# A change to a kernel

A Trainium2 kernel in raw Bass. Each change is traced through the code before it is run; then its result is given, and at the end why.

## The inputs

From the reference program:

~~~python
D_MODEL = 1024
BATCH = 1
SEQ = 256
DEPTH = 2
N_MIXERS = 2
N_EVEN = (DEPTH + 1) // 2
N_ODD = DEPTH // 2
N_MOD = 6
POOL_WINDOWS = (2, 4, 8, 16)
N_POOL_GROUPS = len(POOL_WINDOWS)
POOL_GROUP_DIM = D_MODEL // N_POOL_GROUPS
N_HEADS = 8
HEAD_DIM = D_MODEL // (2 * N_HEADS)
V_HEAD_DIM = 2 * HEAD_DIM
LAMBDA_VEC_INIT_STD = 0.1
N_BUCKETS = 32
MAX_DISTANCE = 128
Q_BLOCK = 128
D_FF = ((8 * D_MODEL // 3 + 255) // 256) * 256
N_EXPERTS = 8
TOP_K = 2
D_FF_EXPERT = 7 * D_MODEL // 2
EPS = 1e-6
kernel_name = "hybrid_pool_diffattn_moe_trunk"
_drawn_inputs = setup_inputs
def setup_inputs(seed: int = 0) -> dict:
    key = jax.random.key(seed)
    ks = jax.random.split(key, 17)
    f32 = jnp.float32
    D = D_MODEL
    nrm = lambda k, shape, fan_in: jax.random.normal(k, shape, f32) * (fan_in ** -0.5)
    return {
        "x": jax.random.normal(ks[0], (BATCH, SEQ, D), f32),
        "c": jax.random.normal(ks[1], (BATCH, D), f32),
        "w_mod": nrm(ks[2], (DEPTH, D, N_MOD * D), D) * 0.5,
        "b_mod": 0.01 * jax.random.normal(ks[3], (DEPTH, N_MOD * D), f32),
        "norm_g": 1.0 + 0.05 * jax.random.normal(ks[4], (DEPTH, 4, D), f32),
        "pool_w": nrm(ks[5], (N_EVEN, N_POOL_GROUPS, POOL_GROUP_DIM, POOL_GROUP_DIM), POOL_GROUP_DIM),
        "pool_scale": 1.0 + 0.1 * jax.random.normal(ks[6], (N_EVEN, D), f32),
        "w_qkv": nrm(ks[7], (N_ODD, D, 3 * D), D),
        "w_o": nrm(ks[8], (N_ODD, D, D), D),
        "subln_g": 1.0 + 0.05 * jax.random.normal(ks[9], (N_ODD, V_HEAD_DIM), f32),
        "lambda_vecs": LAMBDA_VEC_INIT_STD * jax.random.normal(ks[10], (N_ODD, 4, HEAD_DIM), f32),
        "rel_bias": 0.5 * jax.random.normal(ks[11], (N_BUCKETS, N_HEADS), f32),
        "ffn_w_gu": nrm(ks[12], (N_EVEN, D, 2 * D_FF), D),
        "ffn_w_down": nrm(ks[13], (N_EVEN, D_FF, D), D_FF),
        "w_router": nrm(ks[14], (N_ODD, D, N_EXPERTS), D),
        "moe_w_gu": nrm(ks[15], (N_ODD, N_EXPERTS, D, 2 * D_FF_EXPERT), D),
        "moe_w_down": nrm(ks[16], (N_ODD, N_EXPERTS, D_FF_EXPERT, D), D_FF_EXPERT),
    }
def setup_inputs(seed=0):
    import zlib
    import numpy as np
    out = dict(_drawn_inputs(seed))
    spreads = {}
    factors = {}
    for name, (base, spread) in spreads.items():
        noise = np.random.default_rng([zlib.crc32(name.encode()), seed]).standard_normal(out[name].shape)
        drawn = base * np.exp(spread * noise) if base else spread * noise
        out[name] = __import__('jax').numpy.asarray(drawn.astype(out[name].dtype))
    for name, factor in factors.items():
        out[name] = (out[name] * factor).astype(out[name].dtype)
    return out
~~~

## The kernel

This version passes the check below. Parts that the changes do not touch are left out, as marked.

~~~python
import math
from contextlib import ExitStack
import numpy as np
import concourse.bass as bass
from concourse import mybir
from concourse.alu_op_type import AluOpType as ALU
ACT = mybir.ActivationFunctionType
AX_X = mybir.AxisListType.X
F32 = mybir.dt.float32
F32R = mybir.dt.float32r
BF16 = mybir.dt.bfloat16
I32 = mybir.dt.int32
U32 = mybir.dt.uint32
P = 128
D = 1024
S = 256
T = S // P
KC = D // P
EPS = 1e-6
N_MOD = 6
WINDOWS = (2, 4, 8, 16)
NH = 8
HD = 64
N_BUCKETS = 32
MAX_DISTANCE = 128
FF = 2816
NE = 8
FE = 3584
LAMBDA_INIT = 0.8 - 0.6 * math.exp(-0.3 * 1)
NEG = -3.0e38
RAW = 6
SPL = 3
UNIT = 2048
FC = 256
NCF = FF // FC
NCE = FE // FC
MOD_UNITS = N_MOD * KC // 2
R_FFN, Q_FFN = MOD_UNITS, 0
MOD_STEPS = MOD_UNITS // 3
R_QKV, Q_QKV = R_FFN + 3 * NCF + MOD_UNITS, Q_FFN + 3 * NCF
R_WO, Q_WO = R_QKV + 12, Q_QKV + 12
R_MOE, Q_MOE = R_WO + 4, Q_WO + 4
EXPERT_UNITS = 3 * NCE
assert EXPERT_UNITS % RAW == 0 and EXPERT_UNITS % SPL == 0 and MOD_UNITS % RAW == 0
ROW = [[0, 1, 2, 3, 4, 5], [6, 0, 1, 2, 3, 4]]
# ... lines 46 to 70 left out
def build_trunk(nc, x, c, w_mod, b_mod, norm_g, pool_w, pool_scale, w_qkv, w_o, subln_g, lambda_vecs,
                rel_bias, ffn_w_gu, ffn_w_down, w_router, moe_w_gu, moe_w_down,
                consts_in, pool_in, onehot_in, out):
    bias_dram = nc.dram_tensor("bias_by_distance", (NH, S + P), F32, kind="Internal").ap()
    with ExitStack() as ctx:
        def sb(name, shape, dt=F32):
            return ctx.enter_context(nc.sbuf_tensor(name, shape, dt))
        def sem(name):
            return ctx.enter_context(nc.semaphore(name))
# ... lines 80 to 84 left out
        hs = sb("hs", [P, T, D])
        thi = sb("thi", [P, UNIT], F32R)
        tlo = sb("tlo", [P, UNIT], F32R)
# ... lines 88 to 92 left out
        tmp = sb("tmp", [P, 2304])
# ... lines 94 to 98 left out
        ss = sb("ss", [P, 16])
        rstd = sb("rstd", [P, 16])
        minus_half = sb("minus_half", [P, 16])
        lam = sb("lam", [P, 4])
        stat = sb("stat", [P, 2, 3, 4])
        oss = sb("oss", [P, T, NH])
        posm = sb("posm", [P, T, NE])
        gates = sb("gates", [P, T, NE])
        flag = sb("flag", [P, 1], I32)
        ident, ones, before, slots, reverse = (consts[:, i, :] for i in range(5))
        thi3 = thi[:, :].rearrange("p (k s) -> p k s", k=KC)
        tlo3 = tlo[:, :].rearrange("p (k s) -> p k s", k=KC)
        ghi = thi[:, 0:D].rearrange("p (k s) -> p k s", k=KC)
# ... lines 112 to 123 left out
        moe_out = scr[:, 2048:4096].rearrange("p (t d) -> p t d", t=T)
        y_e = scr[:, 4096:5120]
# ... lines 126 to 131 left out
        sel = tmp[:, 1024:1280].rearrange("p (t s) -> p t s", t=T)
        selg = tmp[:, 1280:1536].rearrange("p (t s) -> p t s", t=T)
        selg_t = tmp[:, 1536:1792]
# ... lines 135 to 139 left out
        mask = rt[:, 96:112].rearrange("p (t e) -> p t e", t=T)
# ... lines 141 to 144 left out
        ps = ctx.enter_context(nc.psum_tensor("ps", [P, 8, 512], F32))
        def bank(b, n=512):
            return ps[:, b, 0:n]
        raw_loaded = [sem(f"raw_loaded{i}") for i in range(RAW)]
        hi_ready = sem("hi_ready")
        unit_done = sem("unit_done")
        unit_used = sem("unit_used")
# ... lines 152 to 209 left out
        e2_ready = sem("e2_ready")
        mask_ready = sem("mask_ready")
        pos_ps = sem("pos_ps")
        route_ready = sem("route_ready")
        over_ready = sem("over_ready")
        sel_ready = sem("sel_ready")
        selt_ps = sem("selt_ps")
        selt_ready = sem("selt_ready")
        g_ps = sem("g_ps")
        g_hi = sem("g_hi")
        g_lo = sem("g_lo")
        e_sg = sem("e_sg")
        e_act = sem("e_act")
# ... lines 223 to 225 left out
        y_ready = sem("y_ready")
        scat_ps = sem("scat_ps")
        scat_done = sem("scat_done")
# ... lines 229 to 231 left out
        def _(sp):
            def load(r, rounds, halves):
                if r >= RAW:
                    sp.wait_ge(unit_done, r - RAW + 1 + rounds * RAW)
                dst = raw[:, r % RAW, :]
                for view, src in halves(dst):
                    sp.dma_start(view, src).then_inc(raw_loaded[r % RAW], 16)
            def mod_unit(l, pair, g):
                def halves(dst):
                    for kk in range(2):
                        yield (dst[:, kk * D:(kk + 1) * D],
                               w_mod[l].rearrange("(p k) f -> p k f", k=KC)[:, pair * 2 + kk, g * D:(g + 1) * D])
                return halves
            def gu_unit(w, width, chunk, kh):
                def halves(dst):
                    v = dst.rearrange("p (k g j) -> p k g j", k=4, g=2)
                    src = w.rearrange("(k p) f -> p k f", p=P)
                    for g in range(2):
                        yield v[:, :, g, :], src[:, kh * 4:kh * 4 + 4, bass.ds(chunk * FC + g * width, FC)]
                return halves
            def down_unit(w, chunk):
                def halves(dst):
                    for j in range(2):
                        yield dst[:, j * D:(j + 1) * D], w[bass.ds((chunk * 2 + j) * P, P), :]
                return halves
            def col_unit(w, col, kh):
                def halves(dst):
                    v = dst.rearrange("p (k j) -> p k j", k=4)
                    src = w.rearrange("(k p) f -> p k f", p=P)
                    for i in range(2):
                        yield v[:, 2 * i:2 * i + 2, :], src[:, kh * 4 + 2 * i:kh * 4 + 2 * i + 2, col:col + 512]
                return halves
# ... lines 264 to 293 left out
            def experts(ps_no):
                base = R_MOE + ps_no * NE * EXPERT_UNITS
                with sp.Fori(0, NE) as e:
                    gu, dn, eo = moe_w_gu[0, e], moe_w_down[0, e], e * (EXPERT_UNITS // RAW)
                    for s in range(2):
                        load(base + 2 * s, eo, gu_unit(gu, FE, s, 0))
                        load(base + 2 * s + 1, eo, gu_unit(gu, FE, s, 1))
                    with sp.Fori(0, (NCE - 2) // 2) as it:
                        for st in range(2):
                            r, ro = base + 4 + 3 * st, eo + it
                            load(r, ro, gu_unit(gu, FE, it * 2 + st + 2, 0))
                            load(r + 1, ro, gu_unit(gu, FE, it * 2 + st + 2, 1))
                            load(r + 2, ro, down_unit(dn, it * 2 + st))
                    load(base + 40, eo, down_unit(dn, NCE - 2))
                    load(base + 41, eo, down_unit(dn, NCE - 1))
# ... lines 309 to 333 left out
            def next_gain(i):
                l, j = divmod(i - 1, 4)
                pool.wait_ge(row_done, 6 * l + (1, 2, 4, 5)[j] + 1)
                pool.dma_start(gain[:, :], norm_g[i // 4, i % 4, :].partition_broadcast(P)).then_inc(gain_loaded, 16)
            pool.memset(minus_half[:, :], -0.5).then_inc(half_ready, 1)
            pool.wait_ge(half_ready, 1)
            def inverse_roots(i, col):
                for t in range(T):
                    cc = 4 * i + col + t
                    pool.wait_ge(ms_ready, cc + 1)
                    pool.tensor_tensor(rstd[:, cc:cc + 1], ss[:, cc:cc + 1], minus_half[:, 0:1], ALU.pow).then_inc(rstd_ready, 1)
# ... lines 345 to 375 left out
        def _(act):
            def high(r, q, rounds=0, qo=0):
                act.wait_ge(raw_loaded[r % RAW], 32 * (r // RAW + 1) + 32 * rounds)
                if q >= SPL - 1:
                    act.wait_ge(unit_used, max(q - SPL + 1, 1) + qo)
                act.activation(whi[:, q % SPL, :], raw[:, r % RAW, :], ACT.Copy).then_inc(hi_ready, 1)
            def square_x(i):
                for t in range(T):
                    if i == 0:
                        act.wait_ge(x_loaded, 16)
                    else:
                        act.wait_ge(x_done, T * (i - 1) + t + 1)
                    act.activation(hs[:, t, :], xs[:, t, :], ACT.Square,
                                   accum_out=ss[:, 4 * i + t:4 * i + t + 1]).then_inc(ss_ready, 1)
            def high_transposed(i):
                for b in range(4):
                    act.wait_ge(ht_ps, 4 * (i - 1) + b + 1)
                    act.activation(thi[:, 512 * b:512 * b + 512], bank(b), ACT.Copy).then_inc(ht_hi, 1)
            def square_y_psum(i, q_end):
                act.wait_ge(unit_used, q_end)
                for t in range(T):
                    act.activation(ysb[:, t, :].rearrange("p (h d) -> p h d", h=2), ps[:, 4 + 2 * t:6 + 2 * t, :],
                                   ACT.Square, accum_out=ss[:, 4 * i + 2 + t:4 * i + 3 + t]).then_inc(ss_ready, 1)
# ... lines 399 to 413 left out
            def ffn_act(s, it=0):
                act.wait_ge(unit_used, 3 * s + 2 + it * 6)
                b = 2 * (s % 2)
                act.activation(sg.rearrange("p (j s) -> p j s", j=2), ps[:, b:b + 2, 0:FC], ACT.Silu).then_inc(f_sg, 1)
                act.wait_ge(f_act, s + 1 + it * 2)
                act.activation(ahi[:, :], actf, ACT.Copy).then_inc(f_ahi, 1)
            def ffn_step(s, r, mod, it=0):
                q = 2 + 3 * s
                high(r, q, it * 2, it * 6)
                high(r + 1, q + 1, it * 2, it * 6)
                ffn_act(s, it)
                high(r + (5 if mod else 2), q + 2, it * 2, it * 6)
# ... lines 426 to 437 left out
            for b in range(4):
                act.wait_ge(bias_ps, b + 1)
                act.copy(bias_t[:, 2 * b:2 * b + 2, :], bank(b).rearrange("p (h k) -> p h k", h=2)).then_inc(bias_ready, 1)
            def qkv_out(g):
                act.wait_ge(unit_used, Q_QKV + 2 * g + 2)
                src = ps[:, 4 + 2 * (g % 2):6 + 2 * (g % 2), :]
                if g < 4:
                    dst = qk_t[:, 4 * g:4 * g + 4, :].rearrange("p (b m) s -> p b (m s)", b=2)
                else:
                    dst = vs[:, :, (g - 4) * 512:(g - 3) * 512]
                act.copy(dst, src).then_inc(qkv_ready, 1)
            for g in range(1, 6):
                high(R_QKV + 2 * g, Q_QKV + 2 * g)
# ... lines 451 to 453 left out
            def exps(h):
                act.wait_ge(sc_max, h + 1)
                p = h % 2
                for cc in range(2):
                    for t in range(T):
                        k0, k1 = (0, P) if t == 0 else (P, P + S)
                        act.activation(att_s[p][:, cc, k0:k1], att_s[p][:, cc, k0:k1], ACT.Exp, scale=HD ** -0.5,
                                       bias=stat[:, p, 0, 2 * cc + t:2 * cc + t + 1],
                                       accum_out=stat[:, p, 1, 2 * cc + t:2 * cc + t + 1]).then_inc(sc_exp, 1)
            def at_copy(h):
                act.wait_ge(at_ps, h + 1)
                act.copy(att_at[h % 2], bank(4 + h % 2, 384)).then_inc(at_ready, 1)
            def o_copy(h):
                act.wait_ge(o_ps, h + 1)
                act.copy(hs[:, :, h * P:h * P + P], bank(6 + h % 2, S).rearrange("p (t e) -> p t e", t=T)).then_inc(o_ready, 1)
            exps(0)
            for h in range(NH):
# ... lines 471 to 478 left out
            for b in range(4):
                act.wait_ge(ot_ps, b + 1)
                act.activation(thi[:, 512 * b:512 * b + 512], bank(b), ACT.Copy).then_inc(ot_hi, 1)
            high(R_WO + 3, Q_WO + 3)
            square_y_psum(2, Q_MOE)
            square_x(3)
            for b in range(4):
                act.wait_ge(ht_ps, 4 * 2 + b + 1)
                act.copy(ht32[:, 2 * b:2 * b + 2, :], bank(b).rearrange("p (k s) -> p k s", k=2)).then_inc(ht32_ready, 1)
            act.wait_ge(top_ready, 1)
            act.activation(w2[:, 0:2], diff, ACT.Exp).then_inc(e2_ready, 1)
            def experts(ps_no):
                r0, q0, j0 = (R_MOE + ps_no * NE * EXPERT_UNITS, Q_MOE + ps_no * NE * EXPERT_UNITS, ps_no * NE)
                with act.Fori(0, NE) as e:
                    j, ro, qo = e + j0, e * (EXPERT_UNITS // RAW), e * EXPERT_UNITS
                    def silu_gate(s, it=0):
                        used = 2 if s == 0 else 3 * s + s % 2
                        act.wait_ge(unit_used, q0 + used + qo + it * 6)
                        act.activation(sg[:, 0:FC], bank(s % 2)[:, 0:FC], ACT.Silu).then_inc(e_sg, 1)
                    def act_high(s, so=0):
                        act.wait_ge(e_at, j * NCE + s + 1 + so)
                        act.activation(ahi[:, (s % 2) * FC:(s % 2) * FC + FC], bank(2 + s % 2, FC), ACT.Copy).then_inc(e_ahi, 1)
                    for u in range(3):
                        high(r0 + u, q0 + u, ro, qo)
                    act.wait_ge(selt_ps, j + 1)
                    act.copy(selg_t, bank(3, S)).then_inc(selt_ready, 1)
                    for b in range(2):
                        act.wait_ge(g_ps, 2 * j + b + 1)
                        act.activation(thi[:, 512 * b:512 * b + 512], bank(6 + b), ACT.Copy).then_inc(g_hi, 1)
                    high(r0 + 3, q0 + 3, ro, qo)
                    silu_gate(0)
                    with act.Fori(0, (NCE - 2) // 2) as it:
                        for st in range(2):
                            u = 4 + 3 * st
                            high(r0 + u, q0 + u, ro + it, qo + it * 6)
                            high(r0 + u + 1, q0 + u + 1, ro + it, qo + it * 6)
                            act_high(st, it * 2)
                            silu_gate(st + 1, it)
                            high(r0 + u + 2, q0 + u + 2, ro + it, qo + it * 6)
                    act_high(NCE - 2)
                    silu_gate(NCE - 1)
                    high(r0 + 40, q0 + 40, ro, qo)
                    act_high(NCE - 1)
                    high(r0 + 41, q0 + 41, ro, qo)
                    act.wait_ge(unit_used, q0 + EXPERT_UNITS + qo)
                    for b in range(2):
                        act.copy(y_e[:, 512 * b:512 * b + 512], bank(4 + b)).then_inc(y_ready, 1)
            experts(0)
            act.wait_ge(route_ready, 1)
            over = act.value_load(flag[0:1, 0:1], min_val=0, max_val=1)
            with act.If(over > 0):
                experts(1)
        @block.vector
        def _(dve):
            links = [0]
            def link(ins):
                links[0] += 1
                ins.then_inc(link_s, 1)
                dve.wait_ge(link_s, links[0])
            def low(r, q, rounds=0, qo=0):
                dve.wait_ge(hi_ready, q + 1 + qo)
                dve.tensor_tensor(wlo[:, q % SPL, :], raw[:, r % RAW, :], whi[:, q % SPL, :].bitcast(F32),
                                  ALU.subtract).then_inc(unit_done, 1)
            def low_from(dst, src, hi_part, sem_out):
                dve.tensor_tensor(dst, src, hi_part.bitcast(F32), ALU.subtract).then_inc(sem_out, 1)
            def gemv_step(r, row_slots, cols, n, prev, rounds=0, no=0, ro=0):
                for kk in range(2):
                    for u in range(3):
                        if kk == 0:
                            dve.wait_ge(raw_loaded[(r + u) % RAW], 32 * ((r + u) // RAW + 1) + 32 * rounds)
                            if prev is not None:
                                dve.wait_ge(unit_done, prev + u + 1 + ro)
                        else:
                            dve.wait_ge(gemv, 3 * n + u + 1 + no)
                        row = rows[:, row_slots[u], :]
                        dve.scalar_tensor_tensor(row, raw[:, (r + u) % RAW, kk * D:kk * D + D], cols[kk], row,
                                                 ALU.mult, ALU.add).then_inc(unit_done if kk else gemv, 1)
            def finish_rows(l, groups):
                for g in groups:
# ... lines 558 to 567 left out
                    elif g % 3 == 1:
                        dve.scalar_tensor_tensor(row, src, 1.0, gv, ALU.add, ALU.mult).then_inc(row_done, 1)
                    else:
                        dve.tensor_tensor(row, src, gv, ALU.mult).then_inc(row_done, 1)
            def inverse_root(i, t, col):
                dve.wait_ge(ss_ready, 4 * i + col + 1)
                cc = 4 * i + col
                dve.tensor_scalar(ss[:, cc:cc + 1], ss[:, cc:cc + 1], 1.0 / D, EPS, ALU.mult, ALU.add).then_inc(ms_ready, 1)
                dve.wait_ge(rstd_ready, cc + 1)
                return rstd[:, cc:cc + 1]
            def modulated(i):
                l, g = divmod(i, 2)
                dve.wait_ge(row_done, 6 * l + 3 * g + 2)
                for t in range(T):
                    rs = inverse_root(i, t, t)
                    link(dve.scalar_tensor_tensor(hs[:, t, :], xs[:, t, :], rs, rows[:, ROW[l][3 * g + 1], :], ALU.mult, ALU.mult))
                    dve.tensor_tensor(hs[:, t, :], hs[:, t, :], rows[:, ROW[l][3 * g], :], ALU.add).then_inc(h_ready, 1)
            def residual(i, y_of):
                l, g = divmod(i, 2)
                dve.wait_ge(row_done, 6 * l + 3 * g + 3)
                for t in range(T):
                    rs = inverse_root(i, t, 2 + t)
                    y = y_of(t)
                    dst, gv = ysb[:, t, :], rows[:, ROW[l][3 * g + 2], :]
                    if len(y.shape) == 3:
                        dst, gv = (v.rearrange("p (h d) -> p h d", h=2) for v in (dst, gv))
                    link(dve.scalar_tensor_tensor(dst, y, rs, gv, ALU.mult, ALU.mult))
                    dve.tensor_tensor(xs[:, t, :], xs[:, t, :], ysb[:, t, :], ALU.add).then_inc(x_done, 1)
            def low_transposed(i):
                for b in range(4):
                    dve.wait_ge(ht_hi, 4 * (i - 1) + b + 1)
                    low_from(tlo[:, 512 * b:512 * b + 512], bank(b), thi[:, 512 * b:512 * b + 512], ht_lo)
# ... lines 600 to 636 left out
            def ffn_act(s, so=0):
                dve.wait_ge(f_sg, s + 1 + so)
                b = 2 * (s % 2)
                dve.tensor_tensor(actf.rearrange("p (j s) -> p j s", j=2), sg.rearrange("p (j s) -> p j s", j=2),
                                  ps[:, b:b + 2, FC:2 * FC], ALU.mult).then_inc(f_act, 1)
                dve.wait_ge(f_ahi, s + 1 + so)
                low_from(alo[:, :], actf, ahi[:, :], f_alo)
# ... lines 644 to 673 left out
            def row_max(h):
                dve.wait_ge(sc_ps, h + 1)
                p = h % 2
                for cc in range(2):
                    for t in range(T):
                        k0, k1 = (0, P) if t == 0 else (P, P + S)
                        ins = dve.tensor_tensor_reduce(att_s[p][:, cc, k0:k1], ps[:, 2 * p + cc, k0:k1],
                                                       bias_t[:, h, P:S] if t == 0 else bias_t[:, h, :], 1.0, NEG,
                                                       ALU.add, ALU.max, stat[:, p, 0, 2 * cc + t:2 * cc + t + 1])
                link(ins)
                dve.tensor_scalar(stat[:, p, 0, :], stat[:, p, 0, :], -HD ** -0.5, None, ALU.mult).then_inc(sc_max, 1)
# ... lines 685 to 705 left out
            for t in range(T):
                link(dve.tensor_tensor(ysb[:, t, :], hs[:, t, :], hs[:, t, :], ALU.mult))
                link(dve.tensor_reduce(oss[:, t, :], ysb[:, t, :].rearrange("p (h e) -> p h e", h=NH), AX_X, ALU.add))
            dve.tensor_scalar(oss[:, :, :], oss[:, :, :], 1.0 / P, EPS, ALU.mult, ALU.add).then_inc(oms_ready, 1)
            dve.wait_ge(orstd_ready, 1)
            for t in range(T):
                o = hs[:, t, :].rearrange("p (h e) -> p h e", h=NH)
                link(dve.tensor_tensor(o, o, oss[:, t, :].unsqueeze(2).broadcast_to([P, NH, P]), ALU.mult))
                dve.tensor_tensor(o, o, subln[:, :].unsqueeze(1).broadcast_to([P, NH, P]), ALU.mult).then_inc(on_ready, 1)
            for u in range(3):
                low(R_WO + u, Q_WO + u)
# ... lines 717 to 735 left out
            link(ins)
            dve.tensor_tensor(mask, oh[0], oh[1], ALU.add).then_inc(mask_ready, 1)
            dve.wait_ge(e2_ready, 1)
            link(dve.tensor_scalar(w2[:, 2:4], w2[:, 0:2], 1.0, None, ALU.add))
            link(dve.reciprocal(w2[:, 4:6], w2[:, 2:4]))
            link(dve.tensor_tensor(w2[:, 6:8], w2[:, 4:6], w2[:, 0:2], ALU.mult))
            for t in range(T):
                link(dve.tensor_scalar(gates[:, t, :], oh[0][:, t, :], w2[:, 4 + t:5 + t], None, ALU.mult))
                link(dve.scalar_tensor_tensor(gates[:, t, :], oh[1][:, t, :], w2[:, 6 + t:7 + t], gates[:, t, :], ALU.mult, ALU.add))
            dve.wait_ge(pos_ps, 1)
            link(dve.scalar_tensor_tensor(posm[:, :, :], bank(5, 16).rearrange("p (t e) -> p t e", t=T), 1.0, mask, ALU.add, ALU.mult))
            link(dve.tensor_scalar(posm[:, :, :], posm[:, :, :], -1.0, None, ALU.add))
            link(dve.tensor_reduce(cnt[:, 0:1], ps[:, 5, 16:24], AX_X, ALU.max))
            link(dve.tensor_scalar(cnt[:, 1:2], cnt[:, 0:1], float(P), None, ALU.is_gt))
            link(dve.memset(moe_out, 0.0))
            dve.tensor_copy(flag[:, :], cnt[:, 1:2]).then_inc(route_ready, 1)
            def experts(ps_no):
                r0, q0, j0 = (R_MOE + ps_no * NE * EXPERT_UNITS, Q_MOE + ps_no * NE * EXPERT_UNITS, ps_no * NE)
                with dve.Fori(0, NE) as e:
                    j, ro, qo = e + j0, e * (EXPERT_UNITS // RAW), e * EXPERT_UNITS
                    def times_up(s, so=0):
                        dve.wait_ge(e_sg, j * NCE + s + 1 + so)
                        dve.tensor_tensor(actf[:, 0:FC], sg[:, 0:FC], bank(s % 2)[:, FC:2 * FC], ALU.mult).then_inc(e_act, 1)
                    def act_low(s, so=0):
                        dve.wait_ge(e_ahi, j * NCE + s + 1 + so)
                        a = (s % 2) * FC
                        low_from(alo[:, a:a + FC], bank(2 + s % 2, FC), ahi[:, a:a + FC], e_alo)
                    for t in range(T):
                        dve.tensor_scalar(sel[:, t, :], slots, posm[:, t, bass.ds(e, 1)], None, ALU.is_equal).then_inc(sel_ready, 1)
                        dve.tensor_scalar(selg[:, t, :], slots, posm[:, t, bass.ds(e, 1)], gates[:, t, bass.ds(e, 1)],
                                          ALU.is_equal, ALU.mult).then_inc(sel_ready, 1)
                    for u in range(3):
                        low(r0 + u, q0 + u, ro, qo)
                    for b in range(2):
                        dve.wait_ge(g_hi, 2 * j + b + 1)
                        low_from(tlo[:, 512 * b:512 * b + 512], bank(6 + b), thi[:, 512 * b:512 * b + 512], g_lo)
                    low(r0 + 3, q0 + 3, ro, qo)
                    times_up(0)
                    with dve.Fori(0, (NCE - 2) // 2) as it:
                        for st in range(2):
                            u = 4 + 3 * st
                            low(r0 + u, q0 + u, ro + it, qo + it * 6)
                            low(r0 + u + 1, q0 + u + 1, ro + it, qo + it * 6)
                            act_low(st, it * 2)
                            times_up(st + 1, it * 2)
                            low(r0 + u + 2, q0 + u + 2, ro + it, qo + it * 6)
                    act_low(NCE - 2)
                    times_up(NCE - 1)
                    low(r0 + 40, q0 + 40, ro, qo)
                    act_low(NCE - 1)
                    low(r0 + 41, q0 + 41, ro, qo)
                    for t in range(T):
                        for half in range(2):
                            n = 2 * t + half
                            dve.wait_ge(scat_ps, 4 * j + n + 1)
                            dst = moe_out[:, t, half * 512:half * 512 + 512]
                            dve.tensor_tensor(dst, dst, bank(6 + half), ALU.add).then_inc(scat_done, 1)
                dve.wait_ge(scat_done, 4 * (j0 + NE))
            dve.wait_ge(route_ready, 1)
            experts(0)
            over = dve.value_load(flag[0:1, 0:1], min_val=0, max_val=1)
            with dve.If(over > 0):
                link_less = dve.tensor_scalar(posm[:, :, :], posm[:, :, :], float(-P), None, ALU.add)
                link_less.then_inc(over_ready, 1)
                dve.wait_ge(over_ready, 1)
                experts(1)
            for t in range(T):
                dve.tensor_tensor_reduce(ysb[:, t, :], moe_out[:, t, :], moe_out[:, t, :], 1.0, 0.0,
                                         ALU.mult, ALU.add, ss[:, 14 + t:15 + t]).then_inc(ss_ready, 1)
            residual(3, lambda t: moe_out[:, t, :])
        @block.tensor
        def _(pe):
            def row_sum(l, g):
                n = 6 * l + g
                b = 6 if l == 0 else 2 * (g % 2)
                if n % 6 >= (1 if l == 0 else 2):
                    pe.wait_ge(row_done, n - (0 if l == 0 else 1))
                for h in range(2):
                    mm = pe.matmul(bank(b + h), ones, rows[:, ROW[l][g], h * 512:h * 512 + 512], start=True, stop=True)
                mm.then_inc(row_ps, 1)
            def transposes(done):
                for b in range(4):
                    for k in (2 * b, 2 * b + 1):
                        for t in range(T):
                            c0 = (k % 2) * S + t * P
                            mm = pe.transpose(ps[:, b, c0:c0 + P], hs[:, t, k * P:k * P + P], ident)
                    mm.then_inc(done, 1)
            def three(out, a_hi, a_lo, b_hi, b_lo, start, stop, check):
                pe.matmul(out, a_hi, b_hi, start=start, stop=False, skip_group_check=check)
                pe.matmul(out, a_hi, b_lo, start=False, stop=False, skip_group_check=check)
                return pe.matmul(out, a_lo, b_hi, start=False, stop=stop, skip_group_check=check)
            def zero_bank(b):
                for h in range(4):
                    pe.matmul(ps[:, b, h * P:h * P + P], zeros[:, :], zeros[:, :], start=(h == 0), stop=False,
                              skip_group_check=True)
            pe.wait_ge(consts_loaded, 16)
            pe.wait_ge(small_loaded, 80)
            pe.matmul(ps[0:NH, 5, 0:S], relb, onehot, start=True, stop=True).then_inc(dist_ps, 1)
            pe.wait_ge(unit_done, 12)
            for g in range(3):
# ... lines 836 to 884 left out
            def ffn_down(s, r, q, it=0, last=False):
                pe.wait_ge(f_alo, s + 1 + it * 2)
                pe.wait_ge(unit_done, r + 1 + it * 12)
                sl = q % SPL
                for jj in range(2):
                    for t in range(T):
                        a = slice(jj * S + t * P, jj * S + t * P + P)
                        for half in range(2):
                            w = slice(jj * D + half * 512, jj * D + half * 512 + 512)
                            mm = three(bank(4 + 2 * t + half), ahi[:, a], alo[:, a], whi[:, sl, w], wlo[:, sl, w],
                                       False, last and jj == 1, True)
                mm.then_inc(unit_used, 1)
# ... lines 897 to 945 left out
            def scores(h):
                if h >= 2:
                    pe.wait_ge(sc_max, h - 1)
                for cc in range(2):
                    rows_c = slice(cc * HD, cc * HD + HD)
                    b = 2 * (h % 2) + cc
                    pe.matmul(ps[:, b, 0:P], qk_t[rows_c, h, 0:P], qk_t[rows_c, NH + h, 0:P], start=True, stop=True)
                    mm = pe.matmul(ps[:, b, P:P + S], qk_t[rows_c, h, P:S], qk_t[rows_c, NH + h, :], start=True, stop=True)
                mm.then_inc(sc_ps, 1)
            def values(h):
                pe.wait_ge(at_ready, h + 1)
                if h >= 2:
                    pe.wait_ge(o_ready, h - 1)
                b, at, cols = 6 + h % 2, att_at[h % 2], slice(h * P, h * P + P)
                pe.matmul(ps[:, b, 0:P], at[:, 0:P], vs[:, 0, cols], start=True, stop=True)
                pe.matmul(ps[:, b, P:S], at[:, P:2 * P], vs[:, 0, cols], start=True, stop=False)
                pe.matmul(ps[:, b, P:S], at[:, 2 * P:3 * P], vs[:, 1, cols], start=False, stop=True).then_inc(o_ps, 1)
            scores(0)
            for h in range(NH):
# ... lines 965 to 976 left out
            for half in range(2):
                for kh in range(2):
                    r, q = R_WO + 2 * half + kh, Q_WO + 2 * half + kh
                    pe.wait_ge(unit_done, r + 1)
                    for kk in range(4):
                        k, w = 4 * kh + kk, slice(kk * 512, kk * 512 + 512)
                        for t in range(T):
                            mm = three(bank(4 + 2 * t + half), thi3[:, k, t * P:t * P + P], tlo3[:, k, t * P:t * P + P],
                                       whi[:, q % SPL, w], wlo[:, q % SPL, w], k == 0, k == KC - 1, False)
                    mm.then_inc(unit_used, 1)
            pe.wait_ge(h_ready, 4 * T)
            transposes(ht_ps)
# ... lines 989 to 996 left out
            pe.matmul(ps[:, 5, NE:2 * NE], ones, mask[:, 0, :], start=True, stop=False)
            pe.matmul(ps[:, 5, NE:2 * NE], before, mask[:, 1, :], start=False, stop=True)
            pe.matmul(ps[:, 5, 2 * NE:3 * NE], ones, mask[:, 0, :], start=True, stop=False)
            pe.matmul(ps[:, 5, 2 * NE:3 * NE], ones, mask[:, 1, :], start=False, stop=True).then_inc(pos_ps, 1)
            def experts(ps_no):
                r0, q0, j0 = (R_MOE + ps_no * NE * EXPERT_UNITS, Q_MOE + ps_no * NE * EXPERT_UNITS, ps_no * NE)
                with pe.Fori(0, NE) as e:
                    j, ro = e + j0, e * EXPERT_UNITS
                    def gate_up(s, u, it=0):
                        for kh in range(2):
                            pe.wait_ge(unit_done, r0 + u + kh + 1 + ro + it * 6)
                            sl = (q0 + u + kh) % SPL
                            for kk in range(4):
                                k, w = 4 * kh + kk, slice(kk * 512, kk * 512 + 512)
                                mm = three(bank(s % 2), ghi[:, k, :], glo[:, k, :], whi[:, sl, w], wlo[:, sl, w],
                                           k == 0, k == KC - 1, False)
                            mm.then_inc(unit_used, 1)
                    def turn(s, it=0):
                        pe.wait_ge(e_act, j * NCE + s + 1 + it * 2)
                        for jj in range(2):
                            mm = pe.transpose(ps[:, 2 + s % 2, jj * P:jj * P + P], actf[:, jj * P:jj * P + P], ident)
                        mm.then_inc(e_at, 1)
                    def down(s, u, it=0, last=False):
                        pe.wait_ge(e_alo, j * NCE + s + 1 + it * 2)
                        pe.wait_ge(unit_done, r0 + u + 1 + ro + it * 6)
                        sl = (q0 + u) % SPL
                        for jj in range(2):
                            a = slice((s % 2) * FC + jj * P, (s % 2) * FC + jj * P + P)
                            for half in range(2):
                                w = slice(jj * D + half * 512, jj * D + half * 512 + 512)
                                mm = three(bank(4 + half), ahi[:, a], alo[:, a], whi[:, sl, w], wlo[:, sl, w],
                                           False, last and jj == 1, True)
                        mm.then_inc(unit_used, 1)
                    pe.wait_ge(sel_ready, 4 * j + 4)
                    for t in range(T):
                        mm = pe.transpose(ps[:, 3, t * P:t * P + P], selg[:, t, :], ident)
                    mm.then_inc(selt_ps, 1)
                    for b in range(2):
                        for k in range(4 * b, 4 * b + 4):
                            for t in range(T):
                                mm = pe.matmul(ps[:, 6 + b, (k % 4) * P:(k % 4) * P + P], hs[:, t, k * P:k * P + P],
                                               sel[:, t, :], start=(t == 0), stop=(t == T - 1))
                        mm.then_inc(g_ps, 1)
                    pe.wait_ge(g_lo, 2 * j + 2)
                    pe.wait_ge(selt_ready, j + 1)
                    gate_up(0, 0)
                    gate_up(1, 2)
                    turn(0)
                    zero_bank(4)
                    zero_bank(5)
                    with pe.Fori(0, (NCE - 2) // 2) as it:
                        for st in range(2):
                            gate_up(st, 4 + 3 * st, it)
                            turn(st + 1, it)
                            down(st, 6 + 3 * st, it)
                    turn(NCE - 1)
                    down(NCE - 2, 40)
                    down(NCE - 1, 41, last=True)
                    pe.wait_ge(y_ready, 2 * j + 2)
                    for t in range(T):
                        for half in range(2):
                            if t:
                                pe.wait_ge(scat_done, 4 * j + half + 1)
                            pe.matmul(bank(6 + half), selg_t[:, t * P:t * P + P], y_e[:, half * 512:half * 512 + 512],
                                      start=True, stop=True).then_inc(scat_ps, 1)
            pe.wait_ge(route_ready, 1)
            experts(0)
            over = pe.value_load(flag[0:1, 0:1], min_val=0, max_val=1)
            with pe.If(over > 0):
                experts(1)
def kernel(x, c, w_mod, b_mod, norm_g, pool_w, pool_scale, w_qkv, w_o, subln_g, lambda_vecs, rel_bias,
# ... lines 1068 to 1078 left out
    aps = {name: nc.dram_tensor(name, a.shape, F32, kind="ExternalInput").ap() for name, a in arrays.items()}
    out = nc.dram_tensor("out", (1, S, D), F32, kind="ExternalOutput").ap()
# ... lines 1081 to 1084 left out
~~~

## The check

Each version is built for the chip and then run in the instruction-level simulator with its race detector on. The run must end, and the outputs must be finite and agree with the reference within bounds. A version can fail by a data race, a semaphore race, a deadlock, NaN or inf, wrong values, a read of memory that it has not written, or a refusal by the build. The simulator fills memory that was never written with NaN and refuses most reads of bytes that still belong to an earlier tile.

## Change 1, to the kernel above

~~~diff
--- before.py
+++ after.py
@@ -102,7 +102,7 @@
         lam = sb("lam", [P, 4])
         stat = sb("stat", [P, 2, 3, 4])
         oss = sb("oss", [P, T, NH])
-        posm = sb("posm", [P, T, NE])
+        posm = sb("posm", [P, T, NE + 1])
         gates = sb("gates", [P, T, NE])
         flag = sb("flag", [P, 1], I32)
         ident, ones, before, slots, reverse = (consts[:, i, :] for i in range(5))
@@ -213,6 +213,8 @@
         route_ready = sem("route_ready")
         over_ready = sem("over_ready")
         sel_ready = sem("sel_ready")
+        selg_ready = sem("selg_ready")
+        selt_cleared = sem("selt_cleared")
         selt_ps = sem("selt_ps")
         selt_ready = sem("selt_ready")
         g_ps = sem("g_ps")
@@ -489,10 +491,19 @@
             act.activation(w2[:, 0:2], diff, ACT.Exp).then_inc(e2_ready, 1)
             def experts(ps_no):
                 r0, q0, j0 = (R_MOE + ps_no * NE * EXPERT_UNITS, Q_MOE + ps_no * NE * EXPERT_UNITS, ps_no * NE)
+                n0 = ps_no * (NE + 1)
+                def gathered_high(n):
+                    for b in range(2):
+                        act.wait_ge(g_ps, 2 * n + b + 1)
+                        act.activation(thi[:, 512 * b:512 * b + 512], bank(6 + b), ACT.Copy).then_inc(g_hi, 1)
+                def expert_out(used):
+                    act.wait_ge(unit_used, used)
+                    for b in range(2):
+                        act.copy(y_e[:, 512 * b:512 * b + 512], bank(4 + b)).then_inc(y_ready, 1)
+                gathered_high(n0)
                 with act.Fori(0, NE) as e:
                     j, ro, qo = e + j0, e * (EXPERT_UNITS // RAW), e * EXPERT_UNITS
-                    def silu_gate(s, it=0):
-                        used = 2 if s == 0 else 3 * s + s % 2
+                    def silu_gate(s, used, it=0):
                         act.wait_ge(unit_used, q0 + used + qo + it * 6)
                         act.activation(sg[:, 0:FC], bank(s % 2)[:, 0:FC], ACT.Silu).then_inc(e_sg, 1)
                     def act_high(s, so=0):
@@ -500,29 +511,26 @@
                         act.activation(ahi[:, (s % 2) * FC:(s % 2) * FC + FC], bank(2 + s % 2, FC), ACT.Copy).then_inc(e_ahi, 1)
                     for u in range(3):
                         high(r0 + u, q0 + u, ro, qo)
-                    act.wait_ge(selt_ps, j + 1)
-                    act.copy(selg_t, bank(3, S)).then_inc(selt_ready, 1)
-                    for b in range(2):
-                        act.wait_ge(g_ps, 2 * j + b + 1)
-                        act.activation(thi[:, 512 * b:512 * b + 512], bank(6 + b), ACT.Copy).then_inc(g_hi, 1)
+                    expert_out(q0 + qo)
+                    silu_gate(0, 2)
                     high(r0 + 3, q0 + 3, ro, qo)
-                    silu_gate(0)
                     with act.Fori(0, (NCE - 2) // 2) as it:
                         for st in range(2):
                             u = 4 + 3 * st
                             high(r0 + u, q0 + u, ro + it, qo + it * 6)
                             high(r0 + u + 1, q0 + u + 1, ro + it, qo + it * 6)
                             act_high(st, it * 2)
-                            silu_gate(st + 1, it)
+                            silu_gate(st + 1, 4 + 2 * st, it)
                             high(r0 + u + 2, q0 + u + 2, ro + it, qo + it * 6)
                     act_high(NCE - 2)
-                    silu_gate(NCE - 1)
+                    silu_gate(NCE - 1, EXPERT_UNITS - 3)
                     high(r0 + 40, q0 + 40, ro, qo)
+                    act.wait_ge(selt_ps, j + 1)
+                    act.copy(selg_t, bank(0, S)).then_inc(selt_ready, 1)
+                    gathered_high(e + n0 + 1)
                     act_high(NCE - 1)
                     high(r0 + 41, q0 + 41, ro, qo)
-                    act.wait_ge(unit_used, q0 + EXPERT_UNITS + qo)
-                    for b in range(2):
-                        act.copy(y_e[:, 512 * b:512 * b + 512], bank(4 + b)).then_inc(y_ready, 1)
+                expert_out(q0 + NE * EXPERT_UNITS)
             experts(0)
             act.wait_ge(route_ready, 1)
             over = act.value_load(flag[0:1, 0:1], min_val=0, max_val=1)
@@ -743,14 +751,32 @@
                 link(dve.tensor_scalar(gates[:, t, :], oh[0][:, t, :], w2[:, 4 + t:5 + t], None, ALU.mult))
                 link(dve.scalar_tensor_tensor(gates[:, t, :], oh[1][:, t, :], w2[:, 6 + t:7 + t], gates[:, t, :], ALU.mult, ALU.add))
             dve.wait_ge(pos_ps, 1)
-            link(dve.scalar_tensor_tensor(posm[:, :, :], bank(5, 16).rearrange("p (t e) -> p t e", t=T), 1.0, mask, ALU.add, ALU.mult))
-            link(dve.tensor_scalar(posm[:, :, :], posm[:, :, :], -1.0, None, ALU.add))
+            link(dve.scalar_tensor_tensor(posm[:, :, 0:NE], bank(5, 16).rearrange("p (t e) -> p t e", t=T), 1.0, mask, ALU.add, ALU.mult))
+            dve.memset(posm[:, :, NE:NE + 1], -1.0)
+            link(dve.tensor_scalar(posm[:, :, 0:NE], posm[:, :, 0:NE], -1.0, None, ALU.add))
             link(dve.tensor_reduce(cnt[:, 0:1], ps[:, 5, 16:24], AX_X, ALU.max))
             link(dve.tensor_scalar(cnt[:, 1:2], cnt[:, 0:1], float(P), None, ALU.is_gt))
             link(dve.memset(moe_out, 0.0))
             dve.tensor_copy(flag[:, :], cnt[:, 1:2]).then_inc(route_ready, 1)
             def experts(ps_no):
                 r0, q0, j0 = (R_MOE + ps_no * NE * EXPERT_UNITS, Q_MOE + ps_no * NE * EXPERT_UNITS, ps_no * NE)
+                n0 = ps_no * (NE + 1)
+                def select(e):
+                    for t in range(T):
+                        dve.tensor_scalar(sel[:, t, :], slots, posm[:, t, bass.ds(e, 1)], None, ALU.is_equal).then_inc(sel_ready, 1)
+                def gathered_low(n):
+                    for b in range(2):
+                        dve.wait_ge(g_hi, 2 * n + b + 1)
+                        low_from(tlo[:, 512 * b:512 * b + 512], bank(6 + b), thi[:, 512 * b:512 * b + 512], g_lo)
+                def add_scattered(n):
+                    for t in range(T):
+                        for half in range(2):
+                            dve.wait_ge(scat_ps, 4 * n + 2 * t + half + 1)
+                            dst = moe_out[:, t, half * 512:half * 512 + 512]
+                            dve.tensor_tensor(dst, dst, bank(6 - 4 * t + half), ALU.add).then_inc(scat_done, 1)
+                dve.memset(selg_t, 0.0).then_inc(selt_cleared, 1)
+                select(0)
+                gathered_low(n0)
                 with dve.Fori(0, NE) as e:
                     j, ro, qo = e + j0, e * (EXPERT_UNITS // RAW), e * EXPERT_UNITS
                     def times_up(s, so=0):
@@ -760,17 +786,15 @@
                         dve.wait_ge(e_ahi, j * NCE + s + 1 + so)
                         a = (s % 2) * FC
                         low_from(alo[:, a:a + FC], bank(2 + s % 2, FC), ahi[:, a:a + FC], e_alo)
-                    for t in range(T):
-                        dve.tensor_scalar(sel[:, t, :], slots, posm[:, t, bass.ds(e, 1)], None, ALU.is_equal).then_inc(sel_ready, 1)
-                        dve.tensor_scalar(selg[:, t, :], slots, posm[:, t, bass.ds(e, 1)], gates[:, t, bass.ds(e, 1)],
-                                          ALU.is_equal, ALU.mult).then_inc(sel_ready, 1)
                     for u in range(3):
                         low(r0 + u, q0 + u, ro, qo)
-                    for b in range(2):
-                        dve.wait_ge(g_hi, 2 * j + b + 1)
-                        low_from(tlo[:, 512 * b:512 * b + 512], bank(6 + b), thi[:, 512 * b:512 * b + 512], g_lo)
+                    times_up(0)
                     low(r0 + 3, q0 + 3, ro, qo)
-                    times_up(0)
+                    add_scattered(e + n0)
+                    for t in range(T):
+                        dve.tensor_scalar(selg[:, t, :], slots, posm[:, t, bass.ds(e, 1)], gates[:, t, bass.ds(e, 1)],
+                                          ALU.is_equal, ALU.mult).then_inc(selg_ready, 1)
+                    select(e + 1)
                     with dve.Fori(0, (NCE - 2) // 2) as it:
                         for st in range(2):
                             u = 4 + 3 * st
@@ -782,15 +806,11 @@
                     act_low(NCE - 2)
                     times_up(NCE - 1)
                     low(r0 + 40, q0 + 40, ro, qo)
+                    gathered_low(e + n0 + 1)
                     act_low(NCE - 1)
                     low(r0 + 41, q0 + 41, ro, qo)
-                    for t in range(T):
-                        for half in range(2):
-                            n = 2 * t + half
-                            dve.wait_ge(scat_ps, 4 * j + n + 1)
-                            dst = moe_out[:, t, half * 512:half * 512 + 512]
-                            dve.tensor_tensor(dst, dst, bank(6 + half), ALU.add).then_inc(scat_done, 1)
-                dve.wait_ge(scat_done, 4 * (j0 + NE))
+                add_scattered(n0 + NE)
+                dve.wait_ge(scat_done, 4 * (n0 + NE + 1))
             dve.wait_ge(route_ready, 1)
             experts(0)
             over = dve.value_load(flag[0:1, 0:1], min_val=0, max_val=1)
@@ -1000,6 +1020,23 @@
             pe.matmul(ps[:, 5, 2 * NE:3 * NE], ones, mask[:, 1, :], start=False, stop=True).then_inc(pos_ps, 1)
             def experts(ps_no):
                 r0, q0, j0 = (R_MOE + ps_no * NE * EXPERT_UNITS, Q_MOE + ps_no * NE * EXPERT_UNITS, ps_no * NE)
+                n0 = ps_no * (NE + 1)
+                def gather(n):
+                    pe.wait_ge(sel_ready, T * n + T)
+                    for b in range(2):
+                        for k in range(4 * b, 4 * b + 4):
+                            for t in range(T):
+                                mm = pe.matmul(ps[:, 6 + b, (k % 4) * P:(k % 4) * P + P], hs[:, t, k * P:k * P + P],
+                                               sel[:, t, :], start=(t == 0), stop=(t == T - 1))
+                        mm.then_inc(g_ps, 1)
+                def scatter(n):
+                    pe.wait_ge(y_ready, 2 * n + 2)
+                    for t in range(T):
+                        for half in range(2):
+                            pe.matmul(bank(6 - 4 * t + half), selg_t[:, t * P:t * P + P], y_e[:, half * 512:half * 512 + 512],
+                                      start=True, stop=True).then_inc(scat_ps, 1)
+                pe.wait_ge(selt_cleared, ps_no + 1)
+                gather(n0)
                 with pe.Fori(0, NE) as e:
                     j, ro = e + j0, e * EXPERT_UNITS
                     def gate_up(s, u, it=0):
@@ -1027,20 +1064,11 @@
                                 mm = three(bank(4 + half), ahi[:, a], alo[:, a], whi[:, sl, w], wlo[:, sl, w],
                                            False, last and jj == 1, True)
                         mm.then_inc(unit_used, 1)
-                    pe.wait_ge(sel_ready, 4 * j + 4)
-                    for t in range(T):
-                        mm = pe.transpose(ps[:, 3, t * P:t * P + P], selg[:, t, :], ident)
-                    mm.then_inc(selt_ps, 1)
-                    for b in range(2):
-                        for k in range(4 * b, 4 * b + 4):
-                            for t in range(T):
-                                mm = pe.matmul(ps[:, 6 + b, (k % 4) * P:(k % 4) * P + P], hs[:, t, k * P:k * P + P],
-                                               sel[:, t, :], start=(t == 0), stop=(t == T - 1))
-                        mm.then_inc(g_ps, 1)
-                    pe.wait_ge(g_lo, 2 * j + 2)
-                    pe.wait_ge(selt_ready, j + 1)
+                    pe.wait_ge(g_lo, 2 * (e + n0) + 2)
                     gate_up(0, 0)
+                    scatter(e + n0)
                     gate_up(1, 2)
+                    pe.wait_ge(scat_done, 4 * (e + n0) + 4)
                     turn(0)
                     zero_bank(4)
                     zero_bank(5)
@@ -1049,16 +1077,16 @@
                             gate_up(st, 4 + 3 * st, it)
                             turn(st + 1, it)
                             down(st, 6 + 3 * st, it)
+                    pe.wait_ge(selg_ready, T * j + T)
+                    for t in range(T):
+                        mm = pe.transpose(ps[:, 0, t * P:t * P + P], selg[:, t, :], ident)
+                    mm.then_inc(selt_ps, 1)
+                    gather(e + n0 + 1)
                     turn(NCE - 1)
                     down(NCE - 2, 40)
                     down(NCE - 1, 41, last=True)
-                    pe.wait_ge(y_ready, 2 * j + 2)
-                    for t in range(T):
-                        for half in range(2):
-                            if t:
-                                pe.wait_ge(scat_done, 4 * j + half + 1)
-                            pe.matmul(bank(6 + half), selg_t[:, t * P:t * P + P], y_e[:, half * 512:half * 512 + 512],
-                                      start=True, stop=True).then_inc(scat_ps, 1)
+                    pe.wait_ge(selt_ready, j + 1)
+                scatter(n0 + NE)
             pe.wait_ge(route_ready, 1)
             experts(0)
             over = pe.value_load(flag[0:1, 0:1], min_val=0, max_val=1)
~~~

### Trace

1. Hunks in order.
 - `posm` gains a column, `[P, T, NE + 1]`; semaphores `selg_ready` and `selt_cleared` are new.
 - ACT: `gathered_high` (banks 6/7 to `thi`, `g_ps`/`g_hi`), `expert_out` (banks 4/5 to `y_e`, `unit_used`/`y_ready`), new `silu_gate` counts, `selg_t` copied from bank 0.
 - DVE: `posm` writes limited to `0:NE`, a memset of column NE, `select`, `gathered_low`, `add_scattered` (banks 6, 7, 2, 3), a memset of `selg_t`.
 - PE: `gather`, `scatter`, selg transposes into bank 0, moved waits. The scatter of one expert now runs inside the next.

2. New column. `dve.memset(posm[:, :, NE:NE + 1], -1.0)` carries no increment. Can column 8 be read early? Its first reader is `select(e + 1)` at e=7, behind many DVE waits, and the linked `tensor_scalar` follows the memset on the same queue. The Trainium skill says VectorE's queue is strict FIFO; `row_max` likewise links only its last reduce and then reads all of `stat[:, p, 0, :]`. Index `e + 1` peaks at 8 in a width of 9. With `slots` as slot numbers, -1 matches none, so the ninth gather gives zeros. In pass 1 the column is -129. In bounds.

3. Start of pass 0. DVE, after `route_ready`: memset `selg_t` (`selt_cleared`=1), `select(0)` (`sel_ready`=2), then waits `g_hi`. PE waits `selt_cleared` 1 and `sel_ready` 2, gathers to banks 6/7, `g_ps`=2. ACT waits `g_ps` 1, 2 and gives `g_hi`; DVE gives `g_lo`=2. PE in e=0 waits `g_lo` 2. There is no cycle, since ACT's highs come after something PE gives without them. The `thi` write follows all WO matmuls through `g_ps`.

4. Dummy scatter at e=0. `expert_out(q0 + qo)` waits for `Q_MOE`, already reached. Does it copy unwritten or moving PSUM? Banks 4 and 5 were filled over 512 columns by the WO loop, `bank(4 + 2 * t + half)`; bank 5's head then held routing sums. Starts there clear bits, not data (PSUM page of the Trainium skill), and DVE already reads `bank(5, 16)` after a later start in that bank. ACT gets here only after `g_ps`, hence after `route_ready`, so DVE's bank 5 reads are over. `y_e` is finite, `selg_t` is zero, the products are zero. `moe_out` was memset under a link, so adding zeros is harmless.

5. `scatter(n)`, n = e + n0. It waits `y_ready` 2n+2: 2 at e=0, 10 at e=4, 16 at e=7, 18 for the final call. `expert_out` supplies two per trip plus two after the loop, 18. `scat_ps` gains 4 per scatter; `add_scattered(n)` waits 4n+1 to 4n+4; `scat_done` reaches 36 = 4*(NE+1). In pass 1, n0=9 gives first waits of 20 on `y_ready` and 37 on `scat_ps`, continuing the totals.

6. Scatter banks. `bank(6 - 4 * t + half)` is 6, 7, 2, 3. Banks 6/7 held the gather: its readers are covered by `g_lo` 2n+2 before `gate_up(0, 0)`. Banks 2/3 were last read by `act_high` and `act_low` of the previous expert: `down(NCE - 1, ...)` waits the fourteenth `e_alo`, and DVE had waited `e_ahi`. Does `turn(0)` overwrite bank 2 before DVE adds it? `pe.wait_ge(scat_done, 4 * (e + n0) + 4)` sits before `turn(0)`. It also guards `zero_bank(4)` and `zero_bank(5)`: `scat_ps` followed `y_ready`, so ACT's copies of 4/5 are done.

7. Final scatter has no `g_lo` wait. Could it overwrite banks 6/7 under the last `gathered_low`? DVE issues `gathered_low(e + n0 + 1)` before `act_low(NCE - 1)`, and PE's last `down` waits that `e_alo`. Strict FIFO on DVE covers the subtraction; ACT's reads precede the `y_ready` that the scatter waits for. Closed by the `e_alo` wait.

8. Bank 0 for the selg transposes. After the inner loop, chunk 12 used bank 0 and chunk 13 bank 1. The loop's last turn is `turn(2, it=5)`, waiting `e_act` j*14+13, so `times_up(12)` has read bank 0 and its Silu came earlier. PE may write bank 0 while DVE reads bank 1. ACT copies `bank(0, S)` after `selt_ps` j+1; the next `gate_up(0, 0)` follows `selt_ready` j+1. `selg_t` overwritten too soon? `scatter(e + n0)` precedes these transposes on PE and matmuls complete in order.

9. `sel` and `selg`. `sel_ready` has two per select and nine selects per pass: 18; `gather(n)` waits 2n+2, so 18 at n=8 and 20 at n=9. `select(e + 1)` overwrites `sel` only after `add_scattered(e + n0)`, whose scatter follows gather e on PE. `selg_ready` gets two per expert; the wait is 2j+2, with j=8 in pass 1 giving 18. The previous `selg` reader is the transposes of e-1, before scatter e. Gates and positions of e meet `y_e` of e in the next trip, a matched pair.

10. `silu_gate` counts. First 2; in the loop `4 + 2 * st` plus 6 per trip: 4, 6, 10, 12, as the old formula gave for s=1, 2. The last changes from 40 to 39. Is chunk 13 finished at 39? Four units lead, eleven steps of three make 37, and the two of `gate_up` make 39. Bank 1 is complete. `sg` is free because `act_high(12)` waits `e_at`, behind `e_act`.

11. Deadlock at the turn of an expert. ACT: `high(40)` (needs 38 used), `selt_ps`, gather copies, `act_high(13)`, `high(41)` (needs 39). PE: selg transposes, gather, `turn(13)`, downs. DVE: `times_up(13)`, `low(40)`, `gathered_low`, `act_low(13)`, `low(41)`. Each wait points to an earlier item: `turn(13)` needs `e_act`, fed by the Silu before `high(40)`. At the next start PE needs units 0 and 1 only; ACT gives highs 0 to 2, `expert_out`, Silu 0, high 3; DVE gives `times_up(0)` before `low(3)`. PE's scatter needs only `y_ready`, then `gate_up(1, 2)` needs `low(3)`, which DVE issues before waiting on scatter. No loop.

12. `thi`/`tlo` rewritten for expert e+1: all `gate_up` calls of e precede `gather(e + n0 + 1)` on PE, and both writes sit behind `g_ps` and `g_hi`.

13. `moe_out` read-modify-write across experts: the add of e gives `scat_done`, PE waits it before `turn(0)`, and DVE then waits `e_ahi`, downstream of that turn. The final add is followed by DVE's own wait for 36.

14. Longer lives of `y_e`, `sel`, `selg`: the lines defining `sg`, `actf` and other views are left out, so an alias cannot be excluded; nothing printed shows one. Operands stay legal: DVE takes at most one PSUM input, and PE writes only PSUM. Growth is 8 bytes per partition.

15. Forecast: no fault follows from the printed lines. The riskiest access is the final scatter into banks 6/7, closed by the last `e_alo` wait; next is the priming copy of banks 4/5, closed by `g_ps` and the WO writes. A pass is expected, with an unseen alias as the remaining doubt.

Verdict before the run: it passes the check (chance of passing: 87 in 100).

### Result

The version passed the check.

## Why change 1 passed

A near version failed with a data race:

~~~text
RaceCondition: Single-core race (core 0)
WRITE(tmp) without proper synchronization with prior op READ(tmp) which is DVE instruction #476, but this WRITE is only synchronized with DVE instructions through #474.
Prior Instruction I-2394 : DVE TensorTensor wait:S[e_sg]>=R[DVE_tmp_2391] out=[dt.float32@tmp_set+512:[[2304, 128], [1, 256]]] in=[dt.float32@tmp_set:[[2304, 128], [1, 256]], dt.float32@ps_set+256:[[4096, 128], [1, 256]]] op=AluOpType.mult  update:S[e_act]++1
[cut]
~~~

From that version to this one:

~~~diff
--- before.py
+++ after.py
@@ -523,6 +523,6 @@
                             silu_gate(st + 1, 4 + 2 * st, it)
                             high(r0 + u + 2, q0 + u + 2, ro + it, qo + it * 6)
+                    act_high(NCE - 2)
                     silu_gate(NCE - 1, EXPERT_UNITS - 3)
-                    act_high(NCE - 2)
                     high(r0 + 40, q0 + 40, ro, qo)
                     act.wait_ge(selt_ps, j + 1)
@@ -804,6 +804,6 @@
                             times_up(st + 1, it * 2)
                             low(r0 + u + 2, q0 + u + 2, ro + it, qo + it * 6)
+                    act_low(NCE - 2)
                     times_up(NCE - 1)
-                    act_low(NCE - 2)
                     low(r0 + 40, q0 + 40, ro, qo)
                     gathered_low(e + n0 + 1)
~~~

The near version breaks at the last gate chunk of an expert. `silu_gate(NCE - 1, EXPERT_UNITS - 3)` overwrites `sg`, which DVE reads in `times_up` for chunk 12. The new count does not order the two. On PE the last inner step runs `gate_up(st, 4 + 3 * st, it)` before `turn(st + 1, it)`, so 39 units (4 + 11×3 + 2) are used before PE waits for that chunk's `e_act`. The old count, 40, included the `down` after the turn.

What holds is `act_high(NCE - 2)` before the Silu. It waits `e_at` at 13 within the expert. PE raises that in `turn`, after `e_act` reached 13, so the read is finished.

The near version put the Silu before `act_high(NCE - 2)`. Its message names the read: a DVE multiply of `tmp` with `ps_set+256`, that is bank 0, updating `e_act`; this fits chunk 12. The cut text does not show the writer, which is likely the Silu. On DVE the same swap also left `times_up(NCE - 1)` free to overwrite `actf` before PE's turn of chunk 12; no message shows that pair.

The rule, from the code and message: an overwrite of what another engine reads needs a wait that follows the reader's completion.

The trace in hindsight. Step 10 decided it: it recounted 39 units and closed `sg` with `act_high(12)`, `e_at` and `e_act`, the chain the near version loses. Step 15 ranked the final scatter into banks 6/7 as riskiest, while the near version broke at the `sg` overwrite. Step 14 rested on left-out lines for the `sg` and `actf` views. The message shows the multiply reading 256 columns at offset 0 of `tmp` and writing 256 at offset 512, clear of the printed `sel`, `selg` and `selg_t` ranges. The passing run reported no fault from the doubts over the priming copy and the longer-lived buffers; it settles nothing about a chip.

To carry over. When a change lowers a semaphore count before a buffer overwrite, check whether the old count also covered the last reader on another engine, and which remaining wait on the writing queue still does.
